# Hybrid block: two attention branches, a state-space branch and a feed-forward network

A Trainium2 kernel in Tile, and a series of changes to it. Each change is traced through the code, then its result is given.

The kernel projects a normalised sequence of 16 meta tokens and 1024 real tokens into two attention branches and a state-space branch, then adds their outputs and applies a feed-forward network. For the state-space branch, `decay_steps` and `running_sums` form per-head step sizes and running sums for nine blocks, kept in `DT` and `AT`; the running sums are also stored by block in the DRAM tile `s_sum`. `ssd_chunk(c)` walks those blocks: it loads `xs`, `bc` and `R`, transposes on the TensorEngine, forms decays on the ScalarEngine, and splits the elementwise work between the VectorEngine and GPSIMD. A state `S[g]` for each group of eight heads carries from chunk to chunk, and chunks 1 to 8 store their output to `s_y`. The framework derives waits from the reads and writes of each tile, and a tile that reuses a slot waits until the earlier tile's accessors are done.

## The inputs

The reference program's inputs, by name, type and shape:

~~~text
x: float32 [1, 1024, 1024]
meta_tokens: float32 [16, 1024]
mix_norm_g: float32 [1, 1024]
w_in: float32 [1, 1024, 4784]
conv_w: float32 [1, 4, 1536]
conv_b: float32 [1, 1536]
dt_bias: float32 [1, 16]
a_log: float32 [1, 16]
d_skip: float32 [1, 16]
ssm_norm_g: float32 [1, 1024]
q_norm_g: float32 [1, 384]
w_uq: float32 [1, 384, 768]
kv_norm_g: float32 [1, 256]
w_ukv: float32 [1, 256, 1024]
w_out: float32 [1, 2048, 1024]
ffn_norm_g: float32 [1, 1024]
w_gate: float32 [1, 1024, 2816]
w_up: float32 [1, 1024, 2816]
w_down: float32 [1, 2816, 1024]
final_norm_g: float32 [1024]
~~~

## The kernel

This version passes the check below. Parts that the changes do not touch are left out, as marked.

~~~python
import math
from contextlib import ExitStack
import numpy as np
import concourse.bass as bass
import concourse.tile as tile
from concourse import mybir
from concourse.masks import make_identity
from concourse._compat import with_exitstack
F32 = mybir.dt.float32
F32R = mybir.dt.float32r
BF16 = mybir.dt.bfloat16
AF = mybir.ActivationFunctionType
ALU = mybir.AluOpType
AX = mybir.AxisListType
PSUM = bass.MemoryType.PSUM
DRAM = bass.MemoryType.DRAM
D = 1024
KT = D // 128
SEQ = 1024
META = 16
T = SEQ + META
NQ = SEQ // 128
SB_HEADS = 8
MLA_HEADS = 8
SSM_HEADS = 16
CONV_CH = 1536
NCONV = CONV_CH // 128
Q_LORA = 384
KV_LORA = 256
D_FF = 2816
NF = D_FF // 128
NPLAIN = 2
EPS = 1e-6
NEG = -1e30
CH_ALL = [(0, 272), (272, 384), (656, 384)]
CH_REAL = [(0, 512), (512, 512)]
CH_SHORT = [(0, 384), (384, 384), (768, 256)]
BLOCKS = [(0, META)] + [(META + 128 * b, 128) for b in range(NQ)]
# ... lines 39 to 50 left out
def tile_hybrid_block(ctx: ExitStack, tc: tile.TileContext, a: dict):
    nc = tc.nc
    act, dve, pool, pe, sp = nc.scalar, nc.vector, nc.gpsimd, nc.tensor, nc.sync
    PE, DVE, ACT, SP = (getattr(mybir.EngineType, e) for e in ("PE", "DVE", "Activation", "SP"))
    def last_on(engine):
        return next(i for i in reversed(nc.cur_bb.bb.instructions) if i.engine == engine)
    def f32(ap):
        return ap.bitcast(F32)
    dram = ctx.enter_context(tc.tile_pool(name="dram", bufs=1, space=DRAM))
    const = ctx.enter_context(tc.tile_pool(name="const", bufs=1))
    wa = ctx.enter_context(tc.tile_pool(name="wa", bufs=2))
    s_vsb = dram.tile([T + 1, 512], F32, name="s_vsb")
    s_osbh = dram.tile([4, 128, SEQ], F32, name="s_osbh")
    s_osbl = dram.tile([4, 128, SEQ], F32, name="s_osbl")
    s_omla = dram.tile([4, 128, SEQ], F32, name="s_omla")
    s_ossm = dram.tile([8, 128, SEQ], F32, name="s_ossm")
    s_h = dram.tile([8, 128, SEQ], F32, name="s_h")
    s_hops = dram.tile([NF // 2, 8, 128, 512], F32, name="s_hops")
    s_w2 = dram.tile([NF // 2, 128, 512], F32, name="s_w2")
    s_hid = dram.tile([2 * NPLAIN, 128, SEQ], F32, name="s_hid")
    s_y = dram.tile([8, 128, SEQ], F32, name="s_y")
    s_xs = dram.tile([NCONV, 128, T], F32, name="s_xs")
    s_ckv = dram.tile([2, 128, T], F32, name="s_ckv")
    s_cq = dram.tile([3, 128, SEQ], F32, name="s_cq")
    s_kr = dram.tile([64, T], F32, name="s_kr")
    s_krot = dram.tile([32, T], F32, name="s_krot")
    s_kn = dram.tile([4, 128, T], F32, name="s_kn")
    s_qn = dram.tile([4, 128, SEQ], F32, name="s_qn")
    s_qr = dram.tile([2, 128, SEQ], F32, name="s_qr")
    s_v = dram.tile([9, 128, 512], F32, name="s_v")
    s_sum = dram.tile([9, 16, 128], F32, name="s_sum")
    s_inv = dram.tile([MLA_HEADS, SEQ], F32, name="s_inv")
    scratch = wa.tile([128, 1024], F32, tag="wraw", bufs=1, name="masks")
    make_identity(nc, scratch[:, 0:128])
    identr = const.tile([128, 128], F32R, name="identr")
    act.copy(identr, scratch[:, 0:128])
    ident = f32(identr)
    ones = const.tile([128, 128], F32, name="ones")
    dve.memset(ones, 1.0)
    halfcol = const.tile([128, 1], F32, name="halfcol")
    dve.memset(halfcol, 0.5)
    mhalf = const.tile([128, 9], F32, name="mhalf")
    dve.memset(mhalf, -0.5)
    sb_mask = const.tile([128, T], F32, name="sb_mask")
    mla_mask = const.tile([128, 512], F32, name="mla_mask")
# ... lines 96 to 102 left out
    gmix = const.tile([128, KT], F32, name="gmix")
    sp.dma_start(gmix, a["gmix"])
    def load_w(src, cols=1024, wp=None, make=None):
        wp = wp or wa
        raw = wp.tile([128, 1024], F32, tag="wraw", bufs=1, name="wraw")
        sp.dma_start(raw[:, :cols], src)
        hi = make("whi") if make else wp.tile([128, 1024], F32R, tag="whi", name="whi")
        act.copy(hi[:, :cols], raw[:, :cols])
        lo = make("wlo") if make else wp.tile([128, 1024], F32R, tag="wlo", name="wlo")
        pool.tensor_tensor(lo[:, :cols], raw[:, :cols], f32(hi[:, :cols]), op=ALU.subtract)
        return hi, lo
    def dense_fm(dpool, w, nkt, m, mov, chunks, evac):
        hi, lo = w
        for c0, n in chunks:
            ps = dpool.tile([128, 512], F32, tag="d", name="d_ps")
# ... lines 118 to 126 left out
    def token_rstd(cols, ps, squares, blocks, width, bufs=1):
# ... lines 128 to 133 left out
        r = cols.tile([128, nb], F32, tag=f"rc{nb}", bufs=bufs, name="rc")
# ... lines 135 to 143 left out
    def spread(row, r, blocks, t0):
        for e, (b0, w) in enumerate(blocks):
            pe.matmul(
                row[:, b0 - t0 : b0 - t0 + w], r[:w, e : e + 1].to_broadcast([w, 128]), ident[:w, :w], start=True, stop=True
            )
    dpool = ctx.enter_context(tc.tile_pool(name="dpsum", bufs=2, space=PSUM))
    tp_st = ExitStack()
    tp = tp_st.enter_context(tc.tile_pool(name="tp", bufs=2, space=PSUM))
    def bank():
        return dpool.tile([128, 512], F32, tag="d", name="d_ps")
    hn_stack = ExitStack()
    ctx_sb = ExitStack()
    keep = hn_stack.enter_context(tc.tile_pool(name="keep", bufs=1))
    AT = keep.tile([128, 9, 16], F32, name="AT")
    DT = keep.tile([128, 9, 16], F32, name="DT")
    tri = keep.tile([128, 128], F32, name="tri")
    fl = hn_stack.enter_context(tc.tile_pool(name="fl", bufs=2))
    def fill_tile(tag, name):
        return fl.tile([128, 388 if tag == "craw" else 384], F32, tag=tag, name=name)
    hnp = hn_stack.enter_context(tc.tile_pool(name="hnp", bufs=1))
    HH = [hnp.tile([128, T], F32R, name=f"hnh{k}") for k in range(KT)]
    HL = [hnp.tile([128, T], F32R, name=f"hnl{k}") for k in range(KT)]
    p0_st = ExitStack()
    p0 = p0_st.enter_context(tc.tile_pool(name="p0", bufs=1))
    ps0 = p0_st.enter_context(tc.tile_pool(name="ps0", bufs=1, space=PSUM))
    sbq = ctx_sb.enter_context(tc.tile_pool(name="sbq", bufs=4, side="right", reuse_waits="tile"))
    sbv = ctx_sb.enter_context(tc.tile_pool(name="sbv", bufs=2, side="right", reuse_waits="tile"))
    xT = p0.tile([128, KT, T], F32, name="xT")
    raws = [sbq.tile([128, 1024], F32, tag=tag, name="raw") for tag in ("KS", "KS", "K", "K")]
    sqs = [sbq.tile([128, 1024], F32, tag="Q", name="sqs") for _ in range(2)]
    def value_tile(name):
        return sbv.tile([128, 2304], F32R, tag="V", name=name)
    def load_x(i, pairs=range(0, KT, 2)):
        c = slice(CH_ALL[i][0], sum(CH_ALL[i]))
        for k in pairs:
            sp.dma_start(xT[:, k : k + 2, c], a["xT"][k : k + 2, :, c].rearrange("k p t -> p k t"))
    def first_weight(raw, src, hi, lo, engines, first_hi=None):
        m = 1024 // len(engines)
        for j, eng in enumerate(engines):
# ... lines 183 to 190 left out
    def first_operands(i):
        c = slice(CH_ALL[i][0], sum(CH_ALL[i]))
        for k in range(KT):
            g = gmix[:, k : k + 1]
            act.activation(HH[k][:, c], xT[:, k, c], AF.Identity, scale=g)
            dve.scalar_tensor_tensor(HL[k][:, c], xT[:, k, c], g, f32(HH[k][:, c]), ALU.mult, ALU.subtract)
# ... lines 197 to 210 left out
    def chunk_rstd(i, acc):
        n = CH_ALL[i][1]
        blocks = [(t0 - CH_ALL[i][0], w) for t0, w in BLOCKS[3 * i : 3 * i + 3]]
        ssum = ps0.tile([128, 4], F32, tag="ssum", name="ssum")
        with tc.high_priority(offset=200):
            r = token_rstd(p0, ssum, [acc], blocks, D, bufs=3)
            rrow = ps0.tile([128, 512], F32, tag="rrow", bufs=1, name="rrow")
            spread(rrow, r, blocks, 0)
            row = p0.tile([128, 384], F32, tag="row", bufs=3, name="row")
# ... lines 220 to 233 left out
    def hn_mov(kt, c0, n):
        return HH[kt][:, c0 : c0 + n], HL[kt][:, c0 : c0 + n]
    def hn_real(kt, c0, n):
        return HH[kt][:, META + c0 : META + c0 + n], HL[kt][:, META + c0 : META + c0 + n]
    def meta_tiles(work):
        tiles = [work.tile([128, 256], F32R, tag=f"pm{e}", bufs=1, name="pm") for e in range(2)]
        for t in tiles:
            pool.memset(f32(t), 0.0)
        return tiles
    def weighted_values(tp, pvp, work, j, rows, V, hh, dram_out, pm, base=None):
        pe_even, pe_odd = rows
        out = pvp.tile([128, 512], F32, tag="pv", name="pv")
        def accumulate(blk, ph, pl, c, n, last):
            if last:
                pe.matmul(out[:64, :n], V[:, blk, hh, 0:64], pl[:, c : c + n], start=False, stop=False)
                pe.matmul(out[:, :n], V[:, blk, hh, :], ph[:, c : c + n], start=False, stop=True)
            else:
                pe.matmul(out[:, :n], V[:, blk, hh, :], ph[:, c : c + n], start=False, stop=False)
                pe.matmul(out[:64, :n], V[:, blk, hh, 0:64], pl[:, c : c + n], start=False, stop=False)
        def split(pt, n):
            nb = 4 if work is not sbb else 2
            ph = work.tile([128, 512], F32R, tag="ph", bufs=nb, name="ph")
            pl = work.tile([128, 512], F32R, tag="pl", bufs=nb, name="pl")
            act.copy(ph[:, :n], pt[:, :n])
            dve.tensor_tensor(pl[:, :n], pt[:, :n], f32(ph[:, :n]), op=ALU.subtract)
            return ph, pl
        pt = tp.tile([128, 512], F32, tag="tp", name="ptm")
# ... lines 261 to 265 left out
        for g in range(j + 1):
            last = g == j
            pt = tp.tile([128, 512], F32, tag="tp", name="ptg")
# ... lines 269 to 277 left out
        half = work.tile([64, 256], F32, tag="half", bufs=1, name="half")
# ... lines 279 to 285 left out
        oT = work.tile([64, 256], F32, tag="oT", bufs=2, name="oT")
# ... lines 287 to 295 left out
        else:
            hi, lo = (work.tile([64, 256], F32R, tag=f"oT{x}", bufs=2, name="oTs") for x in "hl")
# ... lines 298 to 300 left out
            sp.dma_start(dram_out[1][:, c], f32(lo))
    def split_values(V, raw, rows, dst, bs):
        act.copy(V[rows, dst, :, 0:64], raw[rows, bs])
        if rows.start > 0:
            return
        pool.tensor_tensor(V[rows, dst, :, 64:128], raw[rows, bs], f32(V[rows, dst, :, 0:64]), op=ALU.subtract)
    def value_parts():
        return (
            (0, [(slice(0, META), slice(0, 1)), (slice(32, 32 + META), slice(0, 1)), (slice(0, 128), slice(1, 5))]),
            (5, [(slice(0, 128), slice(0, 4))]),
        )
    def values_tile(work):
        V = work.tile([128, 2304], F32R, tag="V", name="V")
        pool.memset(f32(V[:, 0:256]), 0.0)
        return V.rearrange("p (b h d) -> p b h d", b=9, h=2)
    def load_values(work, src, p, stage):
        cols = slice(128 * p, 128 * (p + 1))
        V = values_tile(work)
        for b0, parts in value_parts():
            raw = stage.tile([128, 5, 2, 64], F32, tag="vst", bufs=1, name="vst")
            for rows, bs in parts:
                dst = slice(b0 + bs.start, b0 + bs.stop)
                n = rows.stop - rows.start
                sp.dma_start(raw[rows, bs], src[dst, :n, cols].rearrange("b p (h d) -> p b h d", h=2))
            for rows, bs in parts:
                split_values(V, raw, rows, slice(b0 + bs.start, b0 + bs.stop), bs)
        return V
    def load_value_steps(work, stage, p):
        cols = slice(128 * p, 128 * (p + 1))
        V = values_tile(work)
        last = work.tile([128, 2, NQ], F32, tag="vlast", name="vlast")
        for half in (slice(0, 64), slice(64, 128)):
            for h in range(2):
                c0 = 128 * p + 64 * h
                src = s_vsb[META + 128 :: 128, c0 : c0 + 64].rearrange("b d -> d b")
                sp.dma_start(last[half, h], src)
        for b0, parts in value_parts():
            raw = stage.tile([128, 5, 2, 64], F32, tag="vst", bufs=1, name="vst")
            prev = stage.tile([128, 5, 2, 64], F32, tag="vsp", bufs=1, name="vsp")
            for rows, bs in parts:
                t0, _ = BLOCKS[b0 + bs.start]
                nb, n = bs.stop - bs.start, rows.stop - rows.start
                for dst, r0 in ((raw, 1 + t0), (prev, t0)):
                    src = s_vsb[r0 : r0 + nb * n, cols].rearrange("(b p) (h d) -> p b h d", p=n, h=2)
                    sp.dma_start(dst[rows, bs], src)
            for rows, bs in parts:
                pool.tensor_tensor(raw[rows, bs], prev[rows, bs], raw[rows, bs], op=ALU.subtract)
                split_values(V, raw, rows, slice(b0 + bs.start, b0 + bs.stop), bs)
        return V, last
    dx = keep.tile([128, 9 * 16], F32, name="dx")
    def step_sizes():
        NC = 9 * 16
        pt = tp.tile([128, 512], F32, tag="tp", name="dtt")
        def dt_evac(ps, c0, n):
            dtx = fill_tile("cacc", "dtx")
            act.activation(dtx[:16, :n], ps[0:16, :n], AF.Identity, bias=dtb)
            krt = fill_tile("csig", "krt")
            act.copy(krt[:96, :n], ps[:96, :n])
            act.dma_start(s_kr[:, c0 : c0 + n], krt[32:96, :n])
            for b, (t0, w) in enumerate(BLOCKS):
                if c0 <= t0 < c0 + n:
                    pe.transpose(pt[:w, b * 16 : b * 16 + 16], dtx[:16, t0 - c0 : t0 - c0 + w], ident[:16, :16])
        dense_fm(dpool, load_w(a["w_dt"], KT * 96), KT, 96, hn_mov, CH_ALL, dt_evac)
        dve.memset(dx[:, 0:16], 0.0)
        dve.tensor_copy(dx[:META, 0:16], pt[:META, 0:16])
        dve.tensor_copy(dx[:, 16:NC], pt[:, 16:NC])
    def decay_steps():
        NC = 9 * 16
        d1 = fill_tile("craw", "d1")[:, :NC]
        d2 = fill_tile("csig", "d2")[:, :NC]
        dtv = DT.rearrange("p b h -> p (b h)")
        act.activation(d1, dx, AF.Abs)
        act.activation(d1, d1, AF.Exp, scale=-1.0)
        act.activation(acol, acol, AF.Exp)
        dve.tensor_scalar(d2, d1, 2.0, None, ALU.add)
        dve.reciprocal(d2, d2)
        dve.tensor_tensor(d1, d1, d2, op=ALU.mult)
        dve.tensor_tensor(d2, d1, d1, op=ALU.mult)
        dve.tensor_scalar(dtv, d2, 1.0 / 17, None, ALU.mult)
        for k in (15, 13, 11, 9, 7, 5, 3):
            dve.scalar_tensor_tensor(dtv, dtv, 1.0 / k, d2, ALU.add, ALU.mult)
        dve.scalar_tensor_tensor(dtv, dtv, 1.0, d1, ALU.add, ALU.mult)
        dve.tensor_scalar(dtv, dtv, 2.0, None, ALU.mult)
        dve.scalar_tensor_tensor(dtv, dx, 0.0, dtv, ALU.max, ALU.add)
        dve.tensor_scalar(acol, acol, -1.0, None, ALU.mult)
        d13 = d1.rearrange("p (b h) -> p b h", h=16)
        dve.tensor_tensor(d13, DT, acol.unsqueeze(1).to_broadcast([128, 9, 16]), op=ALU.mult)
        return d1
    def running_sums(d1):
        NC = 9 * 16
        pt = tp.tile([128, 512], F32, tag="tp", name="acum")
        pe.matmul(pt[:, :NC], tri, d1, start=True, stop=True)
        dve.tensor_copy(AT.rearrange("p b h -> p (b h)"), pt[:, :NC])
        for i, (t0, n) in enumerate(CH_ALL):
            acs = fill_tile("craw" if i == 2 else "cacc", "acs")[:16]
            pt = tp.tile([128, 512], F32, tag="tp", name="acst")
            for b in range(3 * i, 3 * i + 3):
                b0, w = BLOCKS[b]
                pe.transpose(pt[:16, b0 - t0 : b0 - t0 + w], AT[:w, b, :], ident[:w, :w])
            act.copy(acs[:, :n], pt[:16, :n])
            if i == 0:
                sp.dma_start(s_sum[0, :, :META], acs[:, :META])
            nb = min(3, n // 128)
            src = acs[:, n - 128 * nb : n].rearrange("h (b t) -> h b t", b=nb)
            sp.dma_start(s_sum[3 * i + 3 - nb : 3 * i + 3].rearrange("b h t -> h b t"), src)
    def conv_unit(u):
        lead = 4
# ... lines 408 to 435 left out
    def column_rstd(blocks, nt):
        return token_rstd(keep, bank(), [grow], blocks, 128 * nt)
# ... lines 438 to 440 left out
            def evac(ps, c0, n):
                t = fill_tile("csig", "lat")
                act.copy(t[:, :n], ps[:, :n])
                act.dma_start(dst[u, :, c0 : c0 + n], t[:, :n])
                add_squares(u, t, c0, n)
# ... lines 446 to 468 left out
    def sb_values(g, w, blocks, r=None, banks=None):
        for e, b in enumerate(blocks):
# ... lines 471 to 473 left out
            elif e % 2:
                ps = tp.tile([128, 512], F32, tag="tp", name="v_ps")
            else:
                ps = banks.tile([128, 512], F32, tag="v", bufs=2, name="v_ps")
# ... lines 478 to 484 left out
            with tc.high_priority(offset=1000):
                vs = fl.tile([128, 256], F32, tag="vs", name="vs")
# ... lines 487 to 491 left out
    def sb_project(p):
        Q = [sbq.tile([128, SEQ], F32R, tag="Q", name="Q") for _ in range(2)]
        K = [sbq.tile([128, T], F32R, tag="K", name="K") for _ in range(2)]
        KS = [sbq.tile([128, T], F32R, tag="KS", name="KS") for _ in range(2)]
        lo_h, hi_h = slice(0, 64), slice(64, 128)
        def over_rms(ps, n, row):
            if row is None:
                return ps
            t = fill_tile("cacc", "scaled")
            dve.tensor_tensor(t[:, :n], ps[:, :n], row, op=ALU.mult)
            return t
        def k_evac(ps, c0, n, row=None):
            c = slice(c0, c0 + n)
            ps = over_rms(ps, n, row)
            for h, (mine, other) in enumerate(((lo_h, hi_h), (hi_h, lo_h))):
# ... lines 507 to 509 left out
                dve.tensor_tensor(KS[h][mine, c], ps[mine, :n], f32(K[h][mine, c]), op=ALU.subtract)
        def q_evac(ps, c0, n, row=None):
            c = slice(c0, c0 + n)
            ps = over_rms(ps, n, row)
            for h, (mine, other) in enumerate(((lo_h, hi_h), (hi_h, lo_h))):
                act.copy(Q[h][mine, c], ps[mine, :n])
                dve.tensor_tensor(Q[h][other, c], ps[mine, :n], f32(Q[h][mine, c]), op=ALU.subtract)
        return (Q, K, KS), k_evac, q_evac
    proj, k_evac, q_evac = sb_project(0)
    def first_pair(name):
        return [wa.tile([128, 1024], F32R, tag=tag, name=name) for tag in ("whi", "wlo")]
# ... lines 521 to 532 left out
    zrow = fl.tile([128, 256], F32, tag="vs", name="zrow")[0:1]
# ... lines 534 to 536 left out
    cw = fl.tile([128, NCONV, 4], F32, bufs=1, name="cw")
    cb = fl.tile([128, NCONV], F32, bufs=1, name="cb")
    dtb = fl.tile([16, 1], F32, bufs=1, name="dtb")
    acol = fl.tile([128, 16], F32, bufs=1, name="acol")
# ... lines 541 to 574 left out
    with ctx_sb as st:
        sbb = st.enter_context(tc.tile_pool(name="sbb", bufs=2, side="right", reuse_waits="tile"))
        sc = st.enter_context(tc.tile_pool(name="sc1", bufs=3, space=PSUM, reuse_waits="tile"))
        pvp = st.enter_context(tc.tile_pool(name="pv1", bufs=1, space=PSUM, reuse_waits="tile"))
        def sb_row(Qh, Kh, KSh, i):
            n_all = META + 128 * (i + 1)
            cm = sbb.tile([128, T], F32, tag="cm", bufs=4, name="cm")
            qs = Qh[:, 128 * i : 128 * (i + 1)]
            chunks = key_chunks(i)
            for c0, n in chunks[::-1]:
                ps = sc.tile([128, 512], F32, tag="sc", name="sc_ps")
# ... lines 586 to 592 left out
        def sb_attend(p, proj, values):
            Q, K, KS = proj
            for h in range(2):
                for j in range(NQ // 2):
                    rows = [sb_row(Q[h], K[h], KS[h], 2 * j + e) for e in range(2)]
                    weighted_values(tp, pvp, sbb, j, rows, values[0], h, [x[p, 64 * h : 64 * (h + 1)] for x in (s_osbh, s_osbl)], pms[j % 2], values[1])
                    if p == 1 and h == 0 and j == 1:
                        with tc.issue_after(last_on(PE)), tc.issue_after(last_on(DVE)), tc.issue_after(last_on(ACT)):
# ... lines 601 to 616 left out
    def spread_row(row, r, blocks, chunks, scale=1.0):
        for c0, m in chunks:
            ps = bank()
            inside = [e for e, b in enumerate(blocks) if c0 <= b[0] < c0 + m]
            spread(ps, r[:, inside[0] : inside[-1] + 1], [blocks[e] for e in inside], c0)
            act.activation(row[:, c0 : c0 + m], ps[:, :m], AF.Copy, scale=scale)
    def heads(ap, h=8):
        return ap.rearrange("p (h d) -> p h d", h=h)
    ga = ctx.enter_context(tc.tile_pool(name="ga", bufs=1, side="right", reuse_waits="tile"))
    grow = ga.tile([128, T], F32, name="grow")
    with ExitStack() as st:
        la = st.enter_context(tc.tile_pool(name="la", bufs=1, side="right", reuse_waits="tile"))
        p2_st = ExitStack()
        p2 = p2_st.enter_context(tc.tile_pool(name="p2", bufs=2, side="right", reuse_waits="tile"))
        yps = st.enter_context(tc.tile_pool(name="yps", bufs=4, space=PSUM, reuse_waits="tile"))
        dsk = p2.tile([128, 8], F32, bufs=1, name="dsk")
        sp.dma_start(dsk, a["d_skip"])
        S = [p2.tile([128, 512], F32, bufs=1, name=f"S{g}") for g in range(2)]
        def ssd_chunk(c):
            n = META if c == 0 else 128
            t0 = 0 if c == 0 else META + 128 * (c - 1)
            xs = p2.tile([128, 8, 128], F32, tag="xs", name="xs")
            bc = p2.tile([128, 4, 128], F32, tag="bc", name="bc")
            sp.dma_start(bc[:, :, :n], s_xs[8:12, :, t0 : t0 + n].rearrange("j p t -> p j t"))
            sp.dma_start(xs[:, :, :n], s_xs[0:8, :, t0 : t0 + n].rearrange("j p t -> p j t"))
            if c > 0:
                y = p2.tile([128, 8, 128], F32, tag="y", name="y")
                pool.tensor_tensor(y, xs, dsk.unsqueeze(2).to_broadcast([128, 8, 128]), op=ALU.mult)
            X = p2.tile([128, D], F32, tag="X", name="X")
            Xd = p2.tile([128, D], F32, tag="Xd", bufs=1, name="Xd")
            for g in range(2):
                gs = slice(512 * g, 512 * (g + 1))
                hs = slice(8 * g, 8 * g + 8)
                pt = tp.tile([128, 512], F32, tag="tp", name="xtp")
                for e in range(4):
                    pe.transpose(pt[:n, e * 128 : (e + 1) * 128], xs[:, 4 * g + e, :n], ident)
                dve.tensor_tensor(
                    heads(X[:n, gs]), heads(pt[:n]), DT[:n, c, hs].unsqueeze(2).to_broadcast([n, 8, 64]), op=ALU.mult
                )
            if c < 8:
                btok = p2.tile([128, 256], F32, tag="btok", bufs=1, name="btok")
                pt = tp.tile([128, 512], F32, tag="tp", name="btp")
                for g in range(2):
                    pe.transpose(pt[:n, g * 128 : (g + 1) * 128], bc[:, g, :n], ident)
                act.copy(btok[:n], pt[:n, :256])
            for g in range(2):
                gs = slice(512 * g, 512 * (g + 1))
                hs = slice(8 * g, 8 * g + 8)
                cd = p2.tile([128, 8], F32, tag="cd", name="cd")
                dec = p2.tile([128, 8], F32, tag="dec", name="dec")
                L = p2.tile([128, 8, 128], F32, tag="L", name="L")
                ea = p2.tile([128, 4, 128], F32, tag="yt", bufs=1, name="ea")
                R = p2.tile([128, 8, 128], F32, tag="R", bufs=4, name="R")
                sp.dma_start(R[:, :, :n], s_sum[c, hs, :n].partition_broadcast(128))
                if c < 8:
                    act.activation(cd, R[:, :, n - 1], AF.Exp)
                    dve.tensor_tensor(dec[:n], R[:n, :, n - 1], AT[:n, c, hs], op=ALU.subtract)
                if c > 0:
                    for e in range(2):
                        half = slice(64 * e, 64 * e + 64)
                        act.activation(ea[half], R[half, e::2, :], AF.Exp)
                    for h in range(8):
                        act.activation(
                            L[:, h, :], R[:, h, :], AF.Relu, scale=-1.0, bias=AT[:, c, 8 * g + h : 8 * g + h + 1]
                        )
                if c < 8:
                    act.activation(dec[:n], dec[:n], AF.Exp)
                    pool.tensor_tensor(
                        heads(Xd[:n, gs]), heads(X[:n, gs]), dec[:n].unsqueeze(2).to_broadcast([n, 8, 64]), op=ALU.mult
                    )
                if c > 0:
                    act.activation(L, L, AF.Exp, scale=-1.0)
                    pcb = tp.tile([128, 512], F32, tag="tp", name="cbp")
                    pe.matmul(pcb[:, :128], bc[:, g, :], bc[:, 2 + g, :], start=True, stop=True)
                    cbm = p2.tile([128, 128], F32, tag="cbm", name="cbm")
                    dve.tensor_tensor(cbm, pcb[:, :128], tri, op=ALU.mult)
                    dve.tensor_tensor(L, L, cbm.unsqueeze(1).to_broadcast([128, 8, 128]), op=ALU.mult)
                    yo = yps.tile([128, 512], F32, tag="y", name="yo")
                    for j in range(4):
                        ts = slice(128 * j, 128 * (j + 1))
                        pe.matmul(yo[:, ts], S[g][:, ts], bc[:, 2 + g, :], start=True, stop=True)
                    dve.tensor_tensor(ea, ea, yo.rearrange("p (j t) -> p j t", j=4), op=ALU.mult)
                if c < 8:
                    sps = yps.tile([128, 512], F32, tag="y", name="sps")
                    pe.matmul(sps, btok[:n, g * 128 : (g + 1) * 128], Xd[:n, gs], start=True, stop=True)
                    if c == 0:
                        dve.tensor_copy(S[g], sps)
                    else:
                        pool.tensor_tensor(
                            heads(S[g]), heads(S[g]), cd.unsqueeze(2).to_broadcast([128, 8, 64]), op=ALU.mult
                        )
                        dve.tensor_tensor(S[g], S[g], sps, op=ALU.add)
                if c > 0:
                    yd = yps.tile([128, 512], F32, tag="y", name="yd")
                    for h in range(8):
                        hh = 8 * g + h
                        pe.matmul(
                            yd[64 * (h % 2) : 64 * (h % 2) + 64, 128 * (h // 2) : 128 * (h // 2 + 1)],
                            X[:, hh * 64 : (hh + 1) * 64], L[:, h, :], start=True, stop=True,
                        )
                    yg = y[:, 4 * g : 4 * g + 4]
                    pool.tensor_tensor(yg, yg, ea, op=ALU.add)
                    dve.tensor_tensor(yg, yg, yd.rearrange("p (j t) -> p j t", j=4), op=ALU.add)
            if c > 0:
                act.dma_start(s_y[:, :, 128 * (c - 1) : 128 * c].rearrange("j p t -> p j t"), y)
# ... lines 722 to 726 left out
        gq = la.tile([128, 3], F32, name="gq")
        gkv = la.tile([128, 2], F32, name="gkv")
        sp.dma_start(gq, a["q_g"])
        sp.dma_start(gkv, a["kv_g"])
        def row_tile(name):
            return la.tile([128, T], F32, tag="lraw", bufs=4, name=name)
        def latent(src, nt, n, gain, r, blocks, chunks, scale=1.0):
            H, L = [], []
            for u in range(nt):
                raw = row_tile("lraw")
                sp.dma_start(raw[:, :n], src[u])
                hi = la.tile([128, T], F32R, tag="lat", bufs=6, name="lhi")
                lo = la.tile([128, T], F32R, tag="lat", bufs=6, name="llo")
                act.activation(hi[:, :n], raw[:, :n], AF.Copy, scale=gain[:, u : u + 1])
                dve.scalar_tensor_tensor(
                    lo[:, :n], raw[:, :n], gain[:, u : u + 1], f32(hi[:, :n]), ALU.mult, ALU.subtract
                )
                H.append(hi)
                L.append(lo)
            row = la.tile([128, T], F32, tag="lrow", bufs=1, name="lrow")
            spread_row(row, r, blocks, chunks, scale)
            return (lambda kt, c0, m: (H[kt][:, c0 : c0 + m], L[kt][:, c0 : c0 + m])), row
        def scaled_unit(w, nkt, mov, chunks, n, row, dst):
            t = row_tile("nope")
            def evac(ps, c0, m):
                dve.tensor_tensor(t[:, c0 : c0 + m], ps[:, :m], row[:, c0 : c0 + m], op=ALU.mult)
            dense_fm(dpool, w, nkt, 128, mov, chunks, evac)
            sp.dma_start(dst, t[:, :n])
# ... lines 755 to 802 left out
    def h_tile(name, dt=F32):
        return hp.tile([128, SEQ], dt, tag="h", name=name)
    def hid_tile(name, dt=F32R):
        return hid.tile([128, SEQ], dt, tag="hid", name=name)
    def h_tile(name, dt=F32):
        return hp.tile([128, SEQ], dt, tag="h", name=name)
    with ExitStack() as st:
        ml = st.enter_context(tc.tile_pool(name="ml", bufs=2, side="right", reuse_waits="tile"))
        mr = st.enter_context(tc.tile_pool(name="mr", bufs=2, side="right", reuse_waits="tile"))
        sc = st.enter_context(tc.tile_pool(name="sc4", bufs=3, space=PSUM, reuse_waits="tile"))
        pvp = st.enter_context(tc.tile_pool(name="pv4", bufs=1, space=PSUM, reuse_waits="tile"))
        def mla_load(h):
# ... lines 815 to 819 left out
            ):
                raw = ml.tile([128, T], F32, tag="st", name="st")
                for src, r0, r1 in parts:
                    sp.dma_start(raw[r0:r1, :cols], src)
                hi = ml.tile([128, T], F32R, tag=f"hi{cols}", name="mhi")
                lo = ml.tile([128, T], F32R, tag=f"lo{cols}", name="mlo")
# ... lines 826 to 830 left out
        def mla_row(proj, i, total):
            QH, QL, KH, KL = proj
            n_all = META + 128 * (i + 1)
            pr = mr.tile([128, T], F32, tag="pr", bufs=4, name="pr")
# ... lines 835 to 838 left out
            sm = mr.tile([128, 8], F32, tag="sm", bufs=6, name="sm")
            banks = []
            for x, (c0, n) in enumerate(chunks):
                ps = sc.tile([128, 512], F32, tag="sc", name="sc_ps")
# ... lines 843 to 865 left out
        def mla_head(c):
            nonlocal V
            p, h = c // 2, c % 2
            if h == 0:
                V = load_values(mr, s_v, p, ml)
            proj = mla_load(c)
            inv = mr.tile([128, NQ], F32, tag="inv", bufs=2, name="inv")
# ... lines 873 to 878 left out
        def inverse_sums(c, inv, i0, i1):
            n = i1 - i0
            pt = tp.tile([128, 512], F32, tag="tp", name="invt")
            pe.transpose(pt[:n, 0:128], inv[:, i0:i1], ident)
            rows = mr.tile([NQ, 128], F32, tag="invr", bufs=1, name="invr")[:n]
            dve.reciprocal(rows, pt[:n, 0:128])
            sp.dma_start(s_inv[c, 128 * i0 : 128 * i1].rearrange("(i p) -> i p", p=128), rows)
        V = None
# ... lines 887 to 893 left out
        hp = h_st.enter_context(tc.tile_pool(name="hp", bufs=8, reuse_waits="tile"))
        gssm = ga.tile([128, KT], F32, name="gssm")
# ... lines 896 to 898 left out
        xr = xr_st.enter_context(tc.tile_pool(name="xr", bufs=10, reuse_waits="tile"))
        def xr_tile(dt=F32R):
            return xr.tile([128, 1024], dt, tag="raw", name="raw")
        def xr_raw():
            return xr.tile([128, 1024], F32, tag="tmp", bufs=2, name="xraw")
        def out_rows(src, k0, nk, weights):
            H, L = [], []
# ... lines 906 to 922 left out
            def mov(kt, c0, n):
                return H[kt][:, c0 : c0 + n], L[kt][:, c0 : c0 + n]
# ... lines 925 to 928 left out
                def evac(ps, c0, n):
                    dve.tensor_tensor(hT[f][:, c0 : c0 + n], hT[f][:, c0 : c0 + n], ps, op=ALU.add)
# ... lines 931 to 935 left out
    pp = ctx.enter_context(tc.tile_pool(name="pp", bufs=6, space=PSUM, reuse_waits="tile"))
    HALF = (slice(0, 512), slice(512, 1024))
    def ffn_bank():
        return pp.tile([128, 512], F32, tag="b", name="b_ps")
    def split(hi, lo, value, eng):
        act.copy(hi, value)
        eng.tensor_tensor(lo, value, f32(hi), op=ALU.subtract)
    def sub(out, x, y):
        dve.tensor_tensor(out, x, y, op=ALU.subtract)
    def add(out, x, y, eng=None):
        (eng or dve).tensor_tensor(out, x, y, op=ALU.add)
    UH, UL = {}, {}
    cols = ctx.enter_context(tc.tile_pool(name="cols", bufs=1, side="right", reuse_waits="tile"))
    gffn = cols.tile([128, KT], F32, name="gffn")
    sp.dma_start(gffn, a["ffn_g"])
    gfin = cols.tile([128, KT], F32, name="gfin")
    sp.dma_start(gfin, a["fin_g"])
    hid = ctx.enter_context(tc.tile_pool(name="hid", bufs=9, side="right", reuse_waits="tile"))
    hic = ctx.enter_context(tc.tile_pool(name="hic", bufs=1, side="right", reuse_waits="tile"))
    hib = ctx.enter_context(tc.tile_pool(name="hib", bufs=2, side="right", reuse_waits="tile"))
    tq = ctx.enter_context(tc.tile_pool(name="tq", bufs=10, side="right", reuse_waits="tile"))
    ub_st = ExitStack()
    ub = ub_st.enter_context(tc.tile_pool(name="ub", bufs=5, side="right", reuse_waits="tile"))
    ue = ub_st.enter_context(tc.tile_pool(name="ue", bufs=2, side="right", reuse_waits="tile"))
    uc = ub_st.enter_context(tc.tile_pool(name="uc", bufs=1, side="right", reuse_waits="tile"))
    def q_tile(name):
        return tq.tile([128, 512], F32, tag="q", name=name)
    def row_sums(squares):
        blocks = [(128 * b, 128) for b in range(4)]
        r = token_rstd(cols, bank(), squares, blocks, D, bufs=2)
        return r, blocks
    def row_spread(r, blocks):
        ps = bank()
        spread(ps, r, blocks, 0)
        return ps
    def normed(k, c):
        u = hT[k][:, HALF[c]]
        dve.scalar_tensor_tensor(u, u, gffn[:, k : k + 1], row, ALU.mult, ALU.mult)
        return u
    nhid = 0
    def hid_tile(name, dt=F32R):
        nonlocal nhid
        pl, bufs = {1: (hic, 1), 2: (hib, 2), 3: (hib, 2)}.get(nhid % 12, (hid, 9))
        nhid += 1
        return pl.tile([128, SEQ], dt, tag="hid", bufs=bufs, name=name)
    def raw_tile(pl, src=None, dt=F32):
        t = pl.tile([128, 1024], dt, tag="raw", bufs={"ub": 5, "ue": 2, "uc": 1}.get(pl.name, 8), name="raw")
        if src is not None:
            sp.dma_start(t, src)
        return t
    def banks4():
        return [ffn_bank(), ffn_bank(), ffn_bank(), bank()]
    def gather(banks, o0, s):
        for o in range(4):
            add(hT[o0 + o][:, s], hT[o0 + o][:, s], banks[o])
    def operand():
        t = hid_tile("op")
        return t[:, HALF[0]], t[:, HALF[1]]
    def u_late(nm, i, value, eng, make):
        t = make(nm, F32R)
        split(t[:, HALF[0]], t[:, HALF[1]], value, eng)
        UH.setdefault(nm, []).append(t[:, HALF[0]])
        UL.setdefault(nm, []).append(t[:, HALF[1]])
# ... lines 999 to 1017 left out
    f1a = f1_st.enter_context(tc.tile_pool(name="f1a", bufs=1, reuse_waits="tile"))
    f1x = f1_st.enter_context(tc.tile_pool(name="f1x", bufs=6, reuse_waits="tile"))
    def f1_tile(pl, tag, bufs, cols=512, dt=F32):
        return pl.tile([128, cols], dt, tag=tag, bufs=bufs, name=tag)
    def load_first(src):
        hi, lo = load_w(src[0])
        return {i + 1: (hi[:, s], lo[:, s]) for i, s in enumerate(HALF)}
    class GateUp:
        def __init__(self, p):
            self.p = p
            self.before, self.h = {}, {}
            self.w, self.raw = [], []
        def load_early(self):
            for src in (a["w_gate"], a["w_up"]):
                raw = wa.tile([128, 1024], F32, tag="wraw", bufs=1, name="wraw")
# ... lines 1033 to 1038 left out
        def load(self, first=True):
            for j, src in enumerate((a["w_gate"], a["w_up"])):
# ... lines 1041 to 1048 left out
                hi = wa.tile([128, 1024], F32R, tag="whi", name="whi")
                lo = wa.tile([128, 1024], F32R, tag="wlo", name="wlo")
                split(hi, lo, raw[0], pool)
                self.w.append({1: (hi[:, HALF[0]], lo[:, HALF[0]]), 2: (hi[:, HALF[1]], lo[:, HALF[1]])})
        def sums(self):
            if self.p == 0:
                self.s2 = [q_tile("s2") for _ in range(2)]
            else:
                both = wa.tile([128, 1024], F32, tag="wraw", bufs=1, name="s2")
# ... lines 1058 to 1063 left out
        def split_sums(self, which=(6, 5, 7, 3, 4)):
            for i in which:
                for j in range(2):
                    a11, a12, a21, a22 = self.raw[j]
                    hi, lo = f1_tile(f1x, "wh", 6, dt=F32R), f1_tile(f1x, "wl", 6, dt=F32R)
                    split(hi, lo, {6: self.s2[j], 5: a11, 7: a21, 3: a12, 4: a22}[i], (dve, pool)[i in (6, 7, 4) or self.p == 0 and i == 5])
                    self.w[j][i] = hi, lo
# ... lines 1071 to 1090 left out
        def store(self, i, h):
            sp.dma_start(s_hops[self.p, i], h)
        def hid_sums(self, q):
            h = self.h
            def into(out, x, y, op):
                pool.tensor_tensor(out, x, y, op=op)
# ... lines 1097 to 1108 left out
        def top(self):
            self.top_first()
            self.top_second()
        def top_first(self):
            A = self.A = [ffn_bank() for _ in range(2)]
            self.product(1, "B11", A, True, True)
            self.r = [grow[:, s] for s in HALF] if self.p == 1 else [f1_tile(f1a, "r", 2) for _ in range(2)]
            with tc.high_priority(offset=2000):
                for j in range(2):
                    act.copy(self.r[j], A[j])
        def top_second(self, part=slice(0, 8)):
            self.product(2, "B21", self.A, False, True, part)
            if part.stop == 8:
                self.out(0, *self.A)
        def rest(self):
            B = [ffn_bank() for _ in range(2)]
# ... lines 1125 to 1131 left out
            C = [ffn_bank() for _ in range(2)]
            def p7():
                self.product(7, "T3", C, True, True)
                for j in range(2):
                    add(u4[j], u4[j], C[j])
            def p3():
                self.product(3, "B22", B, False, True)
                for j in range(2):
                    add(self.r[j], self.r[j], B[j])
# ... lines 1141 to 1148 left out
    NP = NF // 2
# ... lines 1150 to 1243 left out
    def before3():
        unit.split_sums((3,))
    def before7():
        unit.split_sums((7,))
        for i in range(4):
            u_late("T3", i, T3[i], (dve, pool)[i % 2], h_tile)
    def before4():
        unit.split_sums((4,))
        for i in range(4):
            with tc.issue_after(u_done):
                sub(T2[i], u21[i], T2[i])
            u_late("T4", i, T2[i], (dve, pool)[i % 2], h_tile)
    unit.before = {3: before3, 7: before7, 4: before4}
    unit.rest()
    for p in range(1, NP):
# ... lines 1259 to 1264 left out
        if p == NP - 1:
            ub_st.close()
            fr = ctx.enter_context(tc.tile_pool(name="fr", bufs=1, side="right", reuse_waits="tile"))
# ... lines 1268 to 1270 left out
    fo = ctx.enter_context(tc.tile_pool(name="fo", bufs=1, reuse_waits="tile"))
    f2 = ctx.enter_context(tc.tile_pool(name="f2", bufs=1, reuse_waits="tile"))
    nraw = nop = 0
    def next_raw():
        nonlocal nraw
        pl = fr if nraw % 16 < 8 else f2
        nraw += 1
        return raw_tile(pl)
    def operand():
        nonlocal nop
        t = fo.tile([128, 1024], F32R, tag="op", bufs=4, name="op") if nop % 16 >= 12 else hid_tile("op")
        nop += 1
        return t
    hT = [f2.tile([128, SEQ], F32, name=f"hF{k}") for k in range(KT)]
    both = wa.tile([128, 1024], F32, tag="wraw", bufs=1, name="E1")
    E1 = [t[:, s] for t in (grow, both) for s in HALF]
    pending = []
    def operands(i, p):
# ... lines 1289 to 1291 left out
        def load(dst, src):
            sp.dma_start(dst, src)
            return dst
# ... lines 1295 to 1308 left out
        if i == 1 and p < NPLAIN + 2:
            hi, lo = (wa.tile([128, 1024], F32R, tag=f"w{x}", name=f"w{x}") for x in ("hi", "lo"))
# ... lines 1311 to 1327 left out
    A = banks4()
# ... lines 1329 to 1331 left out
    B = banks4()
# ... lines 1333 to 1344 left out
    C = banks4()
# ... lines 1346 to 1373 left out
    def last_part(t0, n, by_pe=False, between=None):
# ... lines 1375 to 1377 left out
        def column_sums(o):
            if o == 0:
                sums.extend(ffn_bank() for _ in blocks)
            for (b0, w), ps in zip(blocks, sums):
                pe.matmul(ps[:, 0:1], squares[o][:, b0 : b0 + w], ones[:, 0:1], start=(o == 0), stop=(o == KT - 1))
# ... lines 1383 to 1399 left out
        with tc.high_priority(offset=1000):
            if sums:
                r = ga.tile([128, len(blocks)], F32, tag="rl", name="rl")
# ... lines 1403 to 1408 left out
    def last_row(r, blocks):
        row = bank()
        with tc.high_priority(offset=100):
            spread(row, r, blocks, 0)
        return row
    def last_norm(t0, n, row, by_pool, ng):
# ... lines 1415 to 1417 left out
        for o in range(KT):
            if o % ng == 0:
                t = f2.tile([128, 1024], F32, tag="raw", bufs=8, name="outt")[:, : ng * n].rearrange("p (o t) -> p o t", o=ng)
# ... lines 1421 to 1427 left out
    rstds = wa.tile([128, 1024], F32, tag="wraw", bufs=1, name="rstds")
# ... lines 1429 to 1434 left out
def _units(w, width=128):
    k, n = w.shape
    return w.reshape(k // 128, 128, n // width, width).transpose(2, 1, 0, 3).reshape(n // width, 128, -1)
def _cols(g):
    return g.reshape(-1, 128).T
def _layout(x, meta_tokens, mix_norm_g, w_in, conv_w, conv_b, dt_bias, a_log, d_skip, ssm_norm_g,
# ... lines 1441 to 1459 left out
    return {
# ... lines 1461 to 1488 left out
        "q_cos": np.tile(cos[:, META:], (8, 1)),
        "q_sin": np.tile(sin[:, META:], (8, 1)),
    }
def kernel(**inputs):
# ... lines 1493 to 1498 left out
    aps = {
        k: nc.dram_tensor(f"in_{k}_dram", v.shape, mybir.dt.from_np(v.dtype), kind="ExternalInput").ap()
        for k, v in arrays.items()
    }
    aps["out"] = nc.dram_tensor("out_0_dram", (KT, 128, SEQ), F32, kind="ExternalOutput").ap()
# ... lines 1504 to 1509 left out
~~~

## The check

Each version is built for the chip and then run in the instruction-level simulator with its race detector on. The run must end, and the outputs must be finite and agree with the reference within bounds. A version can fail by a data race (a PSUM bank conflict among them), a semaphore race, a deadlock, NaN or inf, wrong values, a read of memory that it has not written, or a refusal by the build. The simulator fills memory that was never written with NaN and refuses most reads of bytes that still belong to an earlier tile. Tile gives a tile its slot at its first write; tiles of one tag take their slots in the order in which the code first writes them, while other ready work may be reordered; a deadlock over slots is found when the kernel is built.

## Change 1, to the kernel above

~~~diff
--- before.py
+++ after.py
@@ -691,11 +691,9 @@
                     cbm = p2.tile([128, 128], F32, tag="cbm", name="cbm")
                     dve.tensor_tensor(cbm, pcb[:, :128], tri, op=ALU.mult)
                     dve.tensor_tensor(L, L, cbm.unsqueeze(1).to_broadcast([128, 8, 128]), op=ALU.mult)
-                    yo = yps.tile([128, 512], F32, tag="y", name="yo")
-                    for j in range(4):
-                        ts = slice(128 * j, 128 * (j + 1))
-                        pe.matmul(yo[:, ts], S[g][:, ts], bc[:, 2 + g, :], start=True, stop=True)
-                    dve.tensor_tensor(ea, ea, yo.rearrange("p (j t) -> p j t", j=4), op=ALU.mult)
+                    yd = yps.tile([128, 512], F32, tag="y", name="yd")
+                    def place(h):
+                        return yd[64 * (h % 2) : 64 * (h % 2) + 64, 128 * (h // 2) : 128 * (h // 2 + 1)]
                 if c < 8:
                     sps = yps.tile([128, 512], F32, tag="y", name="sps")
                     pe.matmul(sps, btok[:n, g * 128 : (g + 1) * 128], Xd[:n, gs], start=True, stop=True)
~~~

The change replaces the yo tile, its four matmuls on S[g] and the multiply of ea by yo with an earlier allocation of yd and a helper place. Two things are to be checked: whether ea carries the contribution of S[g] when it is added into yg, and whether the early yd, rebound by the later yd allocation, leaves the slots of tag "y" in yps free for the tiles that follow.

`act.activation(ea[half], R[half, e::2, :], AF.Exp)` fills ea with the exponential of the running sum, per head and token. The removed matmuls multiplied `S[g][:, ts]` by `bc[:, 2 + g, :]`, and the removed `dve.tensor_tensor` scaled that product by ea. With them gone, the next use of ea after the Exp is `pool.tensor_tensor(yg, yg, ea, op=ALU.add)`. S[g] is still scaled by cd and increased by sps, but those lines only feed S[g] itself. What is added into yg is a bare decay factor that contains no state.

The early yd is never written: `place` is defined but not called, and the later `yd = yps.tile(...)` rebinds the name before the first matmul into yd. A tile takes its slot at its first write, so the early one holds none. Each group writes at most sps and the later yd, two tiles over four slots, and both are read by the VectorEngine and freed.

In chunks 1 to 8 every head therefore adds exp(A) where exp(A) times the state product belongs, and `s_y` receives wrong values.

Verdict: it gives wrong values.

Result: the version gave wrong values.

~~~text
output 0 (1, 1024, 1024): relative error 9.076e-02 (under 2e-2 is asked for); farthest at (0, 640, 125): -5.022354602813721 for 20.666227340698242
~~~

## Change 2, to the kernel above

~~~diff
--- before.py
+++ after.py
@@ -348,6 +348,7 @@
                 split_values(V, raw, rows, slice(b0 + bs.start, b0 + bs.stop), bs)
         return V, last
     dx = keep.tile([128, 9 * 16], F32, name="dx")
+    SUMS = keep.tile([128, 2, 9 * 16], F32, name="SUMS")
     def step_sizes():
         NC = 9 * 16
         pt = tp.tile([128, 512], F32, tag="tp", name="dtt")
@@ -391,6 +392,15 @@
         pt = tp.tile([128, 512], F32, tag="tp", name="acum")
         pe.matmul(pt[:, :NC], tri, d1, start=True, stop=True)
         dve.tensor_copy(AT.rearrange("p b h -> p (b h)"), pt[:, :NC])
+        pt = tp.tile([128, 512], F32, tag="tp", name="asum")
+        pe.matmul(pt[:, :16], ones[:META], d1[:META, :16], start=True, stop=True)
+        pe.matmul(pt[:, 16:NC], ones, d1[:, 16:], start=True, stop=True)
+        dve.tensor_copy(SUMS[:, 0], pt[:, :NC])
+        pool.memset(SUMS[:, 1, :16], 0.0)
+        for rows, c in ((slice(0, META), slice(0, 16)), (slice(0, 128), slice(16, NC))):
+            dve.tensor_tensor(
+                SUMS[rows, 1, c], SUMS[rows, 0, c], AT.rearrange("p b h -> p (b h)")[rows, c], op=ALU.subtract
+            )
         for i, (t0, n) in enumerate(CH_ALL):
             acs = fill_tile("craw" if i == 2 else "cacc", "acs")[:16]
             pt = tp.tile([128, 512], F32, tag="tp", name="acst")
@@ -398,8 +408,6 @@
                 b0, w = BLOCKS[b]
                 pe.transpose(pt[:16, b0 - t0 : b0 - t0 + w], AT[:w, b, :], ident[:w, :w])
             act.copy(acs[:, :n], pt[:16, :n])
-            if i == 0:
-                sp.dma_start(s_sum[0, :, :META], acs[:, :META])
             nb = min(3, n // 128)
             src = acs[:, n - 128 * nb : n].rearrange("h (b t) -> h b t", b=nb)
             sp.dma_start(s_sum[3 * i + 3 - nb : 3 * i + 3].rearrange("b h t -> h b t"), src)
@@ -629,6 +637,8 @@
         p2_st = ExitStack()
         p2 = p2_st.enter_context(tc.tile_pool(name="p2", bufs=2, side="right", reuse_waits="tile"))
         yps = st.enter_context(tc.tile_pool(name="yps", bufs=4, space=PSUM, reuse_waits="tile"))
+        decay = p2.tile([128, 2, 9, 16], F32, bufs=1, name="decay")
+        act.activation(decay.rearrange("p e b h -> p e (b h)"), SUMS, AF.Exp)
         dsk = p2.tile([128, 8], F32, bufs=1, name="dsk")
         sp.dma_start(dsk, a["d_skip"])
         S = [p2.tile([128, 512], F32, bufs=1, name=f"S{g}") for g in range(2)]
@@ -662,16 +672,12 @@
             for g in range(2):
                 gs = slice(512 * g, 512 * (g + 1))
                 hs = slice(8 * g, 8 * g + 8)
-                cd = p2.tile([128, 8], F32, tag="cd", name="cd")
-                dec = p2.tile([128, 8], F32, tag="dec", name="dec")
+                cd, dec = decay[:, 0, c, hs], decay[:, 1, c, hs]
                 L = p2.tile([128, 8, 128], F32, tag="L", name="L")
                 ea = p2.tile([128, 4, 128], F32, tag="yt", bufs=1, name="ea")
-                R = p2.tile([128, 8, 128], F32, tag="R", bufs=4, name="R")
-                sp.dma_start(R[:, :, :n], s_sum[c, hs, :n].partition_broadcast(128))
-                if c < 8:
-                    act.activation(cd, R[:, :, n - 1], AF.Exp)
-                    dve.tensor_tensor(dec[:n], R[:n, :, n - 1], AT[:n, c, hs], op=ALU.subtract)
                 if c > 0:
+                    R = p2.tile([128, 8, 128], F32, tag="R", bufs=3, name="R")
+                    sp.dma_start(R, s_sum[c, hs].partition_broadcast(128))
                     for e in range(2):
                         half = slice(64 * e, 64 * e + 64)
                         act.activation(ea[half], R[half, e::2, :], AF.Exp)
@@ -680,7 +686,6 @@
                             L[:, h, :], R[:, h, :], AF.Relu, scale=-1.0, bias=AT[:, c, 8 * g + h : 8 * g + h + 1]
                         )
                 if c < 8:
-                    act.activation(dec[:n], dec[:n], AF.Exp)
                     pool.tensor_tensor(
                         heads(Xd[:n, gs]), heads(X[:n, gs]), dec[:n].unsqueeze(2).to_broadcast([n, 8, 64]), op=ALU.mult
                     )
~~~

The change computes block totals and their differences from AT into SUMS with matmuls on ones, exponentiates them once into decay for cd and dec, and loads R only for c > 0. Two things are to be checked: whether SUMS is fully written with block 0 totalled over its META rows alone, and whether every block of s_sum still read into R is still stored.

The matmul on `ones[:META]` and `d1[:META, :16]` contracts 16 rows and writes columns 0 to 15 on all 128 partitions; the one on `ones` and `d1[:, 16:]` writes columns 16 to 143. Both use start=True in one bank. The Trainium skill's page "PSUM — Partial Sum Buffer" says that this clears written-bits and not data, so the first result survives, and `SUMS[:, 0]` is copied whole. The META limit matters: `dx[:, 0:16]` is zero past row 15, where the softplus still gives ln 2. In `SUMS[:, 1]`, the memset covers all rows of columns 0 to 15, and the subtractions cover rows 0 to 15 there and all rows of columns 16 to 143. No entry is unwritten, and one Exp yields cd and dec.

For i = 0, n = 272 and nb = 2, so `acs[:, 16:272]` goes to `s_sum[1:3]`. For i = 1 and 2, nb = 3 and the stores reach `s_sum[3:6]` and `s_sum[6:9]`. R is now loaded only under `if c > 0:`, for c = 1 to 8, and each load finds its 128 columns stored.

Verdict: it passes the check.

Result: the version passed the check.

## Change 3, to the kernel above

~~~diff
--- before.py
+++ after.py
@@ -680,7 +680,6 @@
                             L[:, h, :], R[:, h, :], AF.Relu, scale=-1.0, bias=AT[:, c, 8 * g + h : 8 * g + h + 1]
                         )
                 if c < 8:
-                    act.activation(dec[:n], dec[:n], AF.Exp)
                     pool.tensor_tensor(
                         heads(Xd[:n, gs]), heads(X[:n, gs]), dec[:n].unsqueeze(2).to_broadcast([n, 8, 64]), op=ALU.mult
                     )
~~~

The change removes the Exp activation applied in place to dec[:n] between the subtraction that fills it and the pool multiply that writes Xd. Two things are to be checked: whether dec[:n] is completely written before pool.tensor_tensor reads it, and whether the value in dec at that read is the decay factor that Xd requires.

`dve.tensor_tensor(dec[:n], R[:n, :, n - 1], AT[:n, c, hs], op=ALU.subtract)` writes all n rows and all eight columns of dec under `if c < 8:`. The pool multiply reads `dec[:n]` under the same condition and is ordered after that write through the tile. Its operand is complete, with n = 16 for chunk 0 and 128 otherwise.

The value there is the block's last running sum minus the token's own. The sums accumulate `d1`, the product of DT, a positive softplus, and acol, which was negated after its Exp; they fall with every token. The difference is therefore a logarithm, zero or negative: 0 at the block's last row and more negative toward its start. A decay factor must be the exponential of that number, 1 at the last row and smaller before it. With the removed line gone, the multiply uses the logarithm itself, so the last token contributes nothing and earlier tokens contribute with the wrong sign and growing size.

cd is still passed through `AF.Exp`, so only the added term is wrong. `sps` carries it into S[g] from chunk 0 on, and yo in chunks 1 to 8 multiplies C by that false state.

Verdict: it gives wrong values.

Result: the version gave wrong values.

~~~text
output 0 (1, 1024, 1024): relative error 6.139e-01 (under 2e-2 is asked for); farthest at (0, 642, 236): 25.322582244873047 for -26.274961471557617
~~~

## Change 4, to the kernel above

~~~diff
--- before.py
+++ after.py
@@ -398,8 +398,6 @@
                 b0, w = BLOCKS[b]
                 pe.transpose(pt[:16, b0 - t0 : b0 - t0 + w], AT[:w, b, :], ident[:w, :w])
             act.copy(acs[:, :n], pt[:16, :n])
-            if i == 0:
-                sp.dma_start(s_sum[0, :, :META], acs[:, :META])
             nb = min(3, n // 128)
             src = acs[:, n - 128 * nb : n].rearrange("h (b t) -> h b t", b=nb)
             sp.dma_start(s_sum[3 * i + 3 - nb : 3 * i + 3].rearrange("b h t -> h b t"), src)
~~~

The change removes the store of acs[:, :META] into s_sum[0, :, :META] from running_sums and leaves the other s_sum stores in place. Two things are to be checked: whether the remaining store for i == 0 covers blocks 1 and 2 of s_sum with the right columns of acs, and whether every part of s_sum that ssd_chunk loads into R has been written.

For i = 0, `CH_ALL` gives t0 = 0 and n = 272. The transposes put block 0 in columns 0 to 15 of acs, block 1 in 16 to 143 and block 2 in 144 to 271. With nb = min(3, 2) = 2, the source is `acs[:, 16:272]` and the target `s_sum[1:3]`, so blocks 1 and 2 receive their own columns. For i = 1 and 2, nb is 3 and the targets are `s_sum[3:6]` and `s_sum[6:9]`.

The three remaining stores thus begin at index 1; index 0 was the target of the removed line. `ssd_chunk` loads R with no condition on c: for c = 0, n is META, and `sp.dma_start(R[:, :, :n], s_sum[c, hs, :n].partition_broadcast(128))` reads 8 heads by 16 columns of `s_sum[0]`. That DRAM was not written, so the simulator supplies NaN, and the load of chunk 0, group 0 meets it first.

This is no mere simulator rule. Chunk 0 computes dec from `R[:n, :, n - 1]` and scales Xd by it, and sps carries the result into S[g], so a chip would carry stale DRAM contents into every later chunk.

Verdict: it produces NaN or inf.

Result: the version produced NaN or inf.

~~~text
NonfiniteError: s_sum_82 has 16384 nan elements, 100%
~~~
